# Model trunk with state-space scan, gated feed-forwards and forget-gate attention

A Trainium2 kernel in raw Bass, and a series of changes to it. Each change is traced through the code, then its result is given.

Ten phases stream weight units from HBM: SP loads each unit into one of two `raw` slots, ScalarE copies its high part into `w_high`, the Vector engine subtracts to get `w_low`, and the PE multiplies both parts against a split activation. A strip of units fills one half of `acc`, which the Vector engine reduces and then scales, adds to `x` or gates, according to the phase's `kind`. Between phases the PE, ScalarE and Vector engine run a state-space scan (`s5`), a forget gate and attention; the Pool engine sums squares for the norms and stages attention operands. Counting semaphores order everything: `raw_loaded`, `w_high_done`, `w_split` and `weights_used` pass units along, `strip_reduced` frees accumulator halves, and `scaled`, `x_updated` and `x_split` publish results.

## The inputs

The reference program's inputs, by name, type and shape:

~~~text
x: float32 [1, 256, 2048]
a_norm: float32 [1, 2048]
a_w_in: float32 [1, 2048, 2048]
a_lambda_re: float32 [1, 128, 64]
a_lambda_im: float32 [1, 128, 64]
a_log_step: float32 [1, 128]
a_b_re: float32 [1, 128, 64, 16]
a_b_im: float32 [1, 128, 64, 16]
a_c_re: float32 [1, 128, 16, 64]
a_c_im: float32 [1, 128, 16, 64]
a_d: float32 [1, 128, 16]
a_w_glu: float32 [1, 2048, 4096]
kv_norm: float32 [2048]
w_k: float32 [2048, 2048]
w_v: float32 [2048, 2048]
w_f: float32 [2048, 16]
b_f: float32 [16]
b_norm: float32 [1, 2048]
b_w_q: float32 [1, 2048, 2048]
b_w_o: float32 [1, 2048, 2048]
ffn_norm: float32 [2, 2048]
ffn_w_up: float32 [2, 2048, 11264]
ffn_conv_w: float32 [2, 3, 5632]
ffn_conv_b: float32 [2, 5632]
ffn_w_down: float32 [2, 5632, 2048]
final_norm: float32 [2048]
~~~

## The kernel

This version passes the check below. Parts that the changes do not touch are left out, as marked.

~~~python
from contextlib import ExitStack
import concourse.bass as bass
from concourse import mybir
ALU = mybir.AluOpType
ACT = mybir.ActivationFunctionType
AX_X = mybir.AxisListType.X
F32 = mybir.dt.float32
F32R = mybir.dt.float32r
I32 = mybir.dt.int32
P = 128
D_MODEL = 2048
SEQ = 256
D_FF = 5632
HEADS = 16
HEAD_DIM = 128
CONV_WIDTH = 3
NORM_EPS = 1e-6
STATE = 64
GROUP = 16
KT = D_MODEL // P
FT = D_FF // P
PAIRS = D_MODEL // GROUP // 2
UNIT_KT = 4
STRIP = 512
CHUNK = 64
CHUNKS = SEQ // CHUNK
SCALE = float(HEAD_DIM) ** -0.5
MASKED = -3.0e38
GAIN_A, GAIN_FFN0, GAIN_KV, GAIN_B, GAIN_FFN1, GAIN_FINAL = range(6)
class Phase:
    units = strips = scale_strips = fin_strips = up_strips = 0
    def __init__(self, kind, strips, kc, w, w0=0, norm=0, gain=None, layer=None, mul=1.0):
        self.kind, self.strips, self.kc = kind, strips, kc
        self.w, self.w0 = w, w0
        self.norm = norm
        self.gain = gain
        self.layer = layer
        self.mul = mul
        self.src = self.dst = None
        self.unit0, self.strip0 = Phase.units, Phase.strips
        self.scale0, self.fin0, self.up0 = Phase.scale_strips, Phase.fin_strips, Phase.up_strips
        Phase.units += strips * kc
        Phase.strips += strips
        Phase.scale_strips += strips * (kind == "scale")
        Phase.fin_strips += strips * (kind in ("glu", "fin"))
        Phase.up_strips += strips * (kind == "up")
class Chain:
    def __init__(self, eng, sem):
        self.eng, self.sem, self.base, self.local = eng, sem, 0, 0
    def step(self, ins):
        ins.then_inc(self.sem, 1)
        self.local += 1
    def wait(self):
        self.eng.wait_ge(self.sem, self.base + self.local)
    def enter(self, i, per):
        self.saved, self.base, self.local = self.base + self.local, self.base + self.local + i * per, 0
    def leave(self, rounds, per):
        assert self.local == per, (self.local, per)
        self.base, self.local = self.saved + rounds * per, 0
def trunk(nc, xT, gains, w_in, w_glu, w_k, w_v, w_f, b_f, w_q, w_o, w_up, w_down, conv, skip_d,
          lam, log_step, b_in, c_out, out):
    Phase.units = Phase.strips = Phase.scale_strips = Phase.up_strips = 0
    Phase.fin_strips = 4
    n_ffn_units = D_FF * 2 // STRIP * 4
    WIN = Phase("scale", 4, 4, w=w_in, w0=0, norm=1)
    GLU = Phase("glu", 8, 4, w=w_glu, w0=0, norm=0, gain=GAIN_FFN0)
    UP0 = Phase("up", 22, 4, w=w_up, w0=0, norm=2, layer=0)
    DOWN0 = Phase("fin", 4, 11, w=w_down, w0=0, norm=0, gain=GAIN_KV)
    KEY = Phase("scale", 4, 4, w=w_k, w0=0, norm=3)
    VAL = Phase("scale", 4, 4, w=w_v, w0=0, norm=0)
    QRY = Phase("scale", 4, 4, w=w_q, w0=0, norm=0)
    WO = Phase("fin", 4, 4, w=w_o, w0=0, norm=0, gain=GAIN_FFN1)
    UP1 = Phase("up", 22, 4, w=w_up, w0=n_ffn_units, norm=4, layer=1)
    DOWN1 = Phase("fin", 4, 11, w=w_down, w0=44, norm=0, gain=GAIN_FINAL)
    PHASES = [WIN, GLU, UP0, DOWN0, KEY, VAL, QRY, WO, UP1, DOWN1]
    with ExitStack() as ctx:
        def sb(name, shape, dt=F32, stack=ctx):
            return stack.enter_context(nc.sbuf_tensor(name, shape, dt))
        def sem(name):
            return ctx.enter_context(nc.semaphore(name))
        acc = ctx.enter_context(nc.psum_tensor("acc", [P, 2, 4, 512], F32))
        x = sb("x", [P, KT, SEQ])
        raw = sb("raw", [P, 2, UNIT_KT, STRIP])
        w_high = sb("w_high", [P, 2, UNIT_KT, STRIP], F32R)
        w_low = sb("w_low", [P, 2, UNIT_KT, STRIP], F32R)
        reduced = sb("reduced", [P, 4, SEQ])
        xg = sb("xg", [P, 4, SEQ])
        square_sum = sb("square_sum", [P, SEQ])
        rstd = sb("rstd", [P, SEQ])
        ones = sb("ones", [P, P])
        ident = sb("ident", [P, P])
        eps = sb("eps", [P, 1])
        g_sb = sb("g_sb", [P, 6, KT])
        conv_sb = sb("conv_sb", [P, 2, CONV_WIDTH + 1, FT])
        d_sb = sb("d_sb", [P, KT])
# ... lines 96 to 128 left out
            st0 = sb("st0", [P, CHUNK, 2, PAIRS], F32, s)
        with ExitStack() as s:
            xq = sb("xq", [P, KT, 2, SEQ], F32R, s)
            kT = sb("kT", [P, HEADS, SEQ], F32, s)
            vT = sb("vT", [P, HEADS, SEQ], F32, s)
            qT = sb("qT", [P, HEADS, SEQ], F32, s)
            c16 = sb("c16", [HEADS, 5, SEQ], F32, s)
            mask = sb("mask", [P, 3 * P], F32, s)
        with ExitStack() as s:
            os_ = sb("os", [P, HEADS, 2, SEQ], F32R, s)
        hs = sb("hs", [P, FT, 2, SEQ], F32R)
        pr = reduced[:].rearrange("p b t -> p (b t)")[:, 0:6 * P].rearrange("p (b k) -> p b k", b=2)
        pt = xg[:].rearrange("p b t -> p (b t)")[:, 0:6 * P].rearrange("p (b k) -> p b k", b=2)
        e16 = sb("e16", [HEADS, HEADS])
        cq = sb("cq", [P, 2, HEADS])
        negmax = sb("negmax", [P, 2, 2])
        row_sum = sb("row_sum", [P, 2, 2])
        row_inv = sb("row_inv", [P, 2, 2])
        WIN.src, GLU.src, UP0.src, DOWN0.src = xs, ys, xs, hs
        KEY.src, VAL.src, QRY.src, WO.src, UP1.src, DOWN1.src = xs, xs, xq, os_, xs, hs
        WIN.dst, KEY.dst, VAL.dst, QRY.dst = u, kT, vT, qT
        QRY.mul = SCALE
        x_loaded = [sem(f"x_loaded{c}") for c in range(4)]
        params_loaded = sem("params_loaded")
        raw_loaded = [sem("raw_loaded0"), sem("raw_loaded1")]
        w_high_done = sem("w_high_done")
        w_split = sem("w_split")
        weights_used = sem("weights_used")
        strip_reduced = sem("strip_reduced")
        scaled = sem("scaled")
        sigmoid_done = sem("sigmoid_done")
        glu_done = sem("glu_done")
        x_updated = sem("x_updated")
        gained = sem("gained")
        x_high = sem("x_high")
        x_split = sem("x_split")
        squares_summed = sem("squares_summed")
        norm_summed = sem("norm_summed")
        root_done = sem("root_done")
        rstd_done = sem("rstd_done")
        gate_scaled = sem("gate_scaled")
        value_scaled = sem("value_scaled")
        conv_started = sem("conv_started")
# ... lines 172 to 217 left out
        def reach(eng, s, count):
            if isinstance(count, int) and count <= 0:
                return
            eng.wait_ge(s, count)
        def pairs_of_strips(eng, ph, body, chain=None, per=0, peel=1):
            for s in range(2 * peel):
                body(s, s % 2)
# ... lines 225 to 236 left out
        def units_through(ph, s):
            return 2 + ph.unit0 + (s + 1) * ph.kc
# ... lines 239 to 253 left out
        def _(sp):
            for c in range(4):
                sp.dma_start(x[:, 4 * c:4 * c + 4], xT[:, 4 * c:4 * c + 4]).then_inc(x_loaded[c], 16)
            for ph in PHASES:
                with sp.Fori(0, ph.strips * ph.kc // 2) as i:
                    for slot in range(2):
                        sp.wait_ge(w_split, i * 2 + (ph.unit0 + slot + 1))
                        sp.dma_start(raw[:, slot].rearrange("p k n -> p (k n)"),
                                     ph.w[bass.ds(i * 2 + (ph.w0 + slot), 1)].rearrange("o p n -> (o p) n")
                                     ).then_inc(raw_loaded[slot], 16)
            for c in range(4):
# ... lines 265 to 268 left out
        def _(pe):
            pe.sem_inc(weights_used, 2)
            pe.wait_ge(consts_done, 2)
            def unit(ph, s, par, c, last_bank_wait=None):
                n = ph.unit0 + s * ph.kc + c
                slot = (par * ph.kc + c) % 2
                pe.wait_ge(w_split, n + 3)
                for k in range(UNIT_KT):
                    for m in range(4):
                        if last_bank_wait and c == 0 and k == 0 and m == 3:
                            pe.wait_ge(*last_bank_wait)
                        kt = c * UNIT_KT + k
                        cols = slice(m * P, (m + 1) * P)
                        first, last = kt == 0, kt == ph.kc * UNIT_KT - 1
                        pe.matmul(acc[:, par, m, :], w_high[:, slot, k, cols],
                                  ph.src[:, kt].rearrange("p h t -> p (h t)"),
                                  start=first, stop=last, skip_group_check=True)
                        mm = pe.matmul(acc[:, par, m, 0:SEQ], w_low[:, slot, k, cols],
                                       ph.src[:, kt, 0], start=False, stop=last,
                                       skip_group_check=True)
                mm.then_inc(weights_used, 1)
            def input_ready(ph, c):
                if ph is WIN:
                    pe.wait_ge(x_split, c + 1)
                elif ph is GLU:
                    pe.wait_ge(y_split, c + 1)
                elif ph is UP0 or ph is UP1:
                    before = GLU if ph is UP0 else WO
                    per = before.strips // 4
                    pe.wait_ge(x_split, before.fin0 + per * (c + 1))
                elif ph is DOWN0 or ph is DOWN1:
                    before = UP0 if ph is DOWN0 else UP1
                    pe.wait_ge(hidden_split, before.up0 + 2 * (c + 1))
                elif ph is KEY:
                    pe.wait_ge(x_split, DOWN0.fin0 + c + 1)
                elif ph is QRY:
                    pe.wait_ge(xq_split, c + 1)
                elif ph is WO:
                    pe.wait_ge(o_split, 4 * c + 4)
            def phase(ph):
                def strip(s, par, first=False, wait3=None):
                    pe.wait_ge(strip_reduced, ph.strip0 + s + 1)
                    for c in range(ph.kc):
                        if first:
                            input_ready(ph, c)
                        unit(ph, s, par, c, wait3)
                strip(0, 0, True)
                if ph.norm:
                    pe.wait_ge(strip_reduced, ph.strip0 + 2)
                    fin_before = {1: 4, 2: GLU.fin0 + 8, 3: DOWN0.fin0 + 4, 4: WO.fin0 + 4}[ph.norm]
                    pe.wait_ge(squares_summed, fin_before)
                    pe.matmul(acc[:, 1, 3, 0:SEQ], ones[:], square_sum[:], start=True, stop=True
                              ).then_inc(norm_summed, 1)
                    strip(1, 1, False, (root_done, ph.norm))
                else:
                    strip(1, 1)
                rest = ph.strips // 2 - 1
                if rest == 1:
                    strip(2, 0)
                    strip(3, 1)
                else:
                    with pe.Fori(0, rest) as i:
                        strip(i * 2 + 2, 0)
                        strip(i * 2 + 3, 1)
            def s5():
                fills = [0]
                def begin():
                    k = fills[0]
                    if k < 2:
                        pe.wait_ge(strip_reduced, WIN.strips + 1 + k)
                    else:
                        pe.wait_ge(s5_evacuated, k - 1)
                    fills[0] += 1
                    return k % 2
                pe.wait_ge(b_bar_ready, 1)
                for f in range(2):
                    par = begin()
                    for j in range(16):
# ... lines 347 to 351 left out
                def inputs(c):
                    tok = slice(c * CHUNK, (c + 1) * CHUNK)
                    for grp in range(4):
                        par = begin()
                        for m in range(4):
                            mt = grp * 4 + m
                            for ri in range(2):
                                for j in range(4):
                                    rows = slice(32 * j, 32 * j + 32)
                                    col = (m * 2 + ri) * CHUNK
                                    ins = pe.matmul(acc[:, par, j, col:col + CHUNK],
                                                    bt[rows, mt, ri, :], u[rows, mt, tok],
                                                    start=True, stop=True)
                        ins.then_inc(s5_filled, 1)
                def outputs(c):
                    tok = slice(c * CHUNK, (c + 1) * CHUNK)
                    st = (st0, st1)[c % 2]
                    par = begin()
                    pe.wait_ge(scanned, c + 1)
                    for mt in range(KT):
                        cols = slice((mt % 8) * CHUNK, (mt % 8 + 1) * CHUNK)
                        pe.matmul(acc[:, par, mt // 8, cols], dg[:, mt, :], u[:, mt, tok],
                                  start=True, stop=False, skip_group_check=True)
                        for j in range(4):
                            for ri in range(2):
                                ins = pe.matmul(acc[32 * j:32 * j + 32, par, mt // 8, cols],
                                                cb[:, ri, 4 * mt + j].rearrange("p g c -> p (g c)"),
                                                st[:, :, ri, 4 * mt + j], start=False,
                                                stop=(ri == 1), skip_group_check=True)
                    ins.then_inc(s5_filled, 1)
                pe.wait_ge(s5_evacuated, 2)
                pe.wait_ge(scaled, WIN.strips)
                inputs(0)
                inputs(1)
                pe.wait_ge(s5_mats_ready, 2)
                outputs(0)
                for c in range(2, CHUNKS):
                    inputs(c)
                    outputs(c - 1)
                outputs(CHUNKS - 1)
                pe.wait_ge(s5_evacuated, fills[0])
            def forget_gate():
                pe.wait_ge(strip_reduced, VAL.strip0 + VAL.strips + 1)
                for kt in range(KT):
                    ins = pe.matmul(acc[0:HEADS, 0, 0, :], wf_sb[:, kt, :],
                                    xs[:, kt].rearrange("p h t -> p (h t)").bitcast(F32),
                                    start=(kt == 0), stop=(kt == KT - 1))
                ins.then_inc(gate_logits, 1)
                pe.wait_ge(gate_taken, 1)
            def attention():
                pe.wait_ge(strip_reduced, QRY.strip0 + QRY.strips + 2)
                pe.wait_ge(c_ready, 1)
                for qb in range(2):
# ... lines 405 to 408 left out
                def scores(h, b):
                    pe.wait_ge(head_staged, h + 1)
                    if not isinstance(h, int) or h >= 2:
                        pe.wait_ge(max_done, h - 1)
                        pe.wait_ge(v_taken, h - 1)
                    s_bank = acc[:, b, 0]
                    pe.matmul(s_bank[:, 0:P], q_st[:, b, 0:P], kT[:, bass.ds(h, 1), 0:P].rearrange("p o t -> p (o t)"),
                              start=True, stop=False)
                    pe.matmul(s_bank[:, 0:P], ones[0:HEADS, :], ck_st[:, b, 0:P], start=False, stop=True)
                    pe.matmul(s_bank[:, P:3 * P], q_st[:, b, P:2 * P],
                              kT[:, bass.ds(h, 1), :].rearrange("p o t -> p (o t)"), start=True, stop=False)
                    pe.matmul(s_bank[:, P:3 * P], ones[0:HEADS, :], ck_st[:, b, :], start=False, stop=True
                              ).then_inc(scores_done, 1)
                    pe.transpose(acc[:, b, 1, 0:P], v_st[:, b, 0:P], ident[:])
                    pe.transpose(acc[:, b, 1, P:2 * P], v_st[:, b, P:2 * P], ident[:]).then_inc(v_turned, 1)
                def mix(h, b):
# ... lines 425 to 429 left out
                    pe.wait_ge(v_taken, h + 1)
                    if not isinstance(h, int) or h >= 2:
                        pe.wait_ge(o_split, h - 1)
                    pe.matmul(acc[:, b, 3, 0:SEQ], v_tok[:, b, 0:P], pt[:, b, 0:SEQ], start=True, stop=False,
                              skip_group_check=True)
                    pe.matmul(acc[:, b, 3, P:SEQ], v_tok[:, b, P:SEQ], pt[:, b, SEQ:3 * P], start=False,
                              stop=True, skip_group_check=True).then_inc(o_done, 1)
                scores(0, 0)
                scores(1, 1)
# ... lines 439 to 445 left out
                pe.wait_ge(o_split, HEADS)
            phase(WIN)
            s5()
            phase(GLU)
            phase(UP0)
            phase(DOWN0)
            phase(KEY)
            phase(VAL)
            forget_gate()
            phase(QRY)
            attention()
            phase(WO)
            phase(UP1)
            phase(DOWN1)
            pe.wait_ge(squares_summed, DOWN1.fin0 + DOWN1.strips)
            pe.wait_ge(strip_reduced, DOWN1.strip0 + DOWN1.strips + 2)
            pe.matmul(acc[:, 1, 3, 0:SEQ], ones[:], square_sum[:], start=True, stop=True).then_inc(norm_summed, 1)
        @block.scalar
        def _(act):
            for dst, src in ((g_sb, gains), (conv_sb, conv), (d_sb, skip_d), (wf_sb, w_f), (bf_sb, b_f),
                             (b_nat, b_in), (c_nat, c_out)):
                act.dma_start(dst[:], src).then_inc(params_loaded, 16)
            for ri in range(2):
                act.dma_start(scr[:, ri], lam[:, ri]).then_inc(params_loaded, 16)
            for g2 in range(2):
                act.dma_start(scr[64 * g2:64 * g2 + 64, 2],
                              log_step[g2:g2 + 1, :].to_broadcast([64, PAIRS])).then_inc(params_loaded, 16)
            def high(ph, s, par, c):
                n = ph.unit0 + s * ph.kc + c
                slot = (par * ph.kc + c) % 2
                act.wait_ge(raw_loaded[slot], loads(ph, s, par, c))
                act.wait_ge(weights_used, n + 1)
                act.activation(w_high[:, slot], raw[:, slot], ACT.Copy).then_inc(w_high_done, 1)
            def loads(ph, s, par, c):
                return (s - par) * (8 * ph.kc) + 16 * ((ph.unit0 + par * ph.kc + c) // 2 + 1)
            def rms_root(n):
                act.wait_ge(norm_summed, n)
                act.activation(rstd[:], acc[:, 1, 3, 0:SEQ], ACT.Sqrt, bias=eps[:], scale=1.0 / D_MODEL
                               ).then_inc(root_done, 1)
            def fin_high(n, tile, nt):
                act.wait_ge(gained, n + 1)
                act.activation(xs[:, bass.ds(tile, nt), 0, :], xg[:, 0:nt], ACT.Copy).then_inc(x_high, 1)
            def epilogue(ph, s, slot):
                if ph.kind == "glu":
                    if slot == 0:
                        act.wait_ge(strip_reduced, ph.strip0 + s + 3)
                        act.activation(value[:], reduced[:, 2:4], ACT.Sigmoid).then_inc(sigmoid_done, 1)
                    if slot == 2:
                        fin_high(ph.fin0 + s, s * 2, 2)
                elif ph.kind == "fin":
                    if slot == 1 and ph is not DOWN1:
                        fin_high(ph.fin0 + s, s * 4, 4)
                elif ph.kind == "up":
                    n = ph.up0 + s
                    if slot == 1:
                        act.wait_ge(gate_scaled, n + 1)
                        reach(act, hidden_ready, n)
                        for j in range(2):
                            ins = act.activation(conv_acc[:, j], gate[:, j, 2:SEQ + 2], ACT.Identity,
                                                 bias=conv_sb[:, ph.layer, 3, bass.ds(s * 2 + j, 1)],
                                                 scale=conv_sb[:, ph.layer, 2, bass.ds(s * 2 + j, 1)])
                        ins.then_inc(conv_started, 1)
                    if slot == 2:
# ... lines 509 to 513 left out
            def phase(ph, before):
                def strip(s, par, prev):
                    for c in range(ph.kc):
                        if ph.norm and isinstance(s, int) and s == 1 and c == 1:
                            rms_root(ph.norm)
                        high(ph, s, par, c)
                        if 1 <= c <= 3:
                            prev(c - 1)
                def body(s, par):
                    first = isinstance(s, int) and s == 0
                    strip(s, par, before if first else (lambda slot: epilogue(ph, s - 1, slot)))
                pairs_of_strips(act, ph, body)
                return lambda slot: epilogue(ph, ph.strips - 1, slot)
            def s5():
                for f in range(2):
# ... lines 529 to 535 left out
                def inputs(c):
                    st = (st0, st1)[c % 2]
                    for grp in range(4):
                        par = fills[0] % 2
                        fills[0] += 1
                        act.wait_ge(s5_filled, fills[0])
                        for j in range(4):
                            q0 = grp * 16 + j
                            dst = st[:, :, :, q0:q0 + 13:4].rearrange("p t r m -> p m r t")
                            ins = act.activation(dst, acc[:, par, j].rearrange(
                                "p (m r t) -> p m r t", m=4, r=2), ACT.Copy)
                        ins.then_inc(s5_evacuated, 1)
                def outputs(c):
                    par = fills[0] % 2
                    fills[0] += 1
                    act.wait_ge(s5_filled, fills[0])
                    for half in range(2):
                        ins = act.activation(u[:, 8 * half:8 * half + 8, c * CHUNK:(c + 1) * CHUNK],
                                             acc[:, par, half].rearrange("p (m t) -> p m t", m=8),
                                             ACT.Gelu_apprx_tanh)
                    ins.then_inc(s5_evacuated, 1)
# ... lines 557 to 567 left out
            def log_sigmoid():
                act.wait_ge(abs_ready, 1)
                act.activation(c16[:, 2], c16[:, 3], ACT.Exp, scale=-1.0).then_inc(soft_done, 1)
                act.wait_ge(abs_ready, 2)
                act.activation(c16[:, 3], c16[:, 4], ACT.Ln).then_inc(soft_done, 1)
# ... lines 573 to 576 left out
                def front(h, b):
                    act.wait_ge(v_turned, h + 1)
                    if not isinstance(h, int) or h >= 2:
                        act.wait_ge(o_done, h - 1)
                    act.activation(v_tok[:, b], acc[:, b, 1, 0:SEQ], ACT.Copy).then_inc(v_taken, 1)
                    act.wait_ge(max_done, h + 1)
                    for j, cols in ((0, slice(0, P)), (1, slice(P, 3 * P))):
                        ins = act.activation(pr[:, b, cols], pr[:, b, cols], ACT.Exp, bias=negmax[:, b, j:j + 1],
                                             accum_out=row_sum[:, b, j:j + 1])
                    ins.then_inc(exp_done, 1)
                def back(h, b):
                    act.wait_ge(probs_turned, h + 1)
                    act.activation(pt[:, b], acc[:, b, 2, 0:3 * P], ACT.Copy).then_inc(probs_taken, 1)
                    act.wait_ge(o_done, h + 1)
                    act.activation(os_[:, bass.ds(h, 1), 0, :].rearrange("p o t -> p (o t)"),
                                   acc[:, b, 3, 0:SEQ], ACT.Copy).then_inc(o_high, 1)
# ... lines 593 to 606 left out
            act.activation(scr[:, 10], scr[:, 9], ACT.Sin).then_inc(trig_done, 1)
            prev = phase(WIN, lambda slot: None)
            def after_win(slot, prev=prev):
                prev(slot)
                if slot == 0:
                    s5()
            prev = phase(GLU, after_win)
            prev = phase(UP0, prev)
            prev = phase(DOWN0, prev)
            prev = phase(KEY, prev)
            def after_key(slot, prev=prev):
                prev(slot)
                act.wait_ge(xq_gained, slot + 1)
                act.activation(xq[:, 4 * slot:4 * slot + 4, 0, :], xg[:], ACT.Copy).then_inc(xq_high, 1)
                if slot == 2:
                    act.wait_ge(xq_gained, 4)
                    act.activation(xq[:, 12:16, 0, :], xg[:], ACT.Copy).then_inc(xq_high, 1)
            prev = phase(VAL, after_key)
            def after_value(slot, prev=prev):
                prev(slot)
                if slot == 0:
                    log_sigmoid()
            prev = phase(QRY, after_value)
            def after_query(slot, prev=prev):
                prev(slot)
                if slot == 0:
                    attention()
            prev = phase(WO, after_query)
            prev = phase(UP1, prev)
            prev = phase(DOWN1, prev)
            rms_root(5)
        @block.vector
        def _(dve):
            dve.sem_inc(w_split, 2)
            dve.sem_inc(strip_reduced, 2)
            dve.sem_inc(scan_step, 2)
            dve.sem_inc(x_updated, 4)
            chain = Chain(dve, dve_chain)
            def low(ph, s, par, c):
                n = ph.unit0 + s * ph.kc + c
                slot = (par * ph.kc + c) % 2
                dve.wait_ge(w_high_done, n + 1)
                dve.tensor_tensor(w_low[:, slot], raw[:, slot], w_high[:, slot].bitcast(F32), ALU.subtract
                                  ).then_inc(w_split, 1)
            def rms_inverse(n):
                dve.wait_ge(root_done, n)
                dve.reciprocal(rstd[:], rstd[:]).then_inc(rstd_done, 1)
                dve.wait_ge(rstd_done, n)
            def all_rows(ap, k):
                return ap.unsqueeze(1).to_broadcast([P, k, SEQ])
            def reduce_strip(ph, s, par):
                dve.wait_ge(weights_used, units_through(ph, s))
                reduced_free(dve, ph, s)
                dve.tensor_reduce(reduced[:], acc[:, par].rearrange("p b (h t) -> p b t h", h=2), AX_X, ALU.add
                                  ).then_inc(strip_reduced, 1)
                dve.wait_ge(strip_reduced, ph.strip0 + s + 3)
            def gain(n, tile, nt, which):
                if n is not None:
                    dve.wait_ge(x_updated, n + 1)
                for j in range(nt):
                    ins = dve.tensor_scalar(xg[:, j], x[:, bass.ds(tile + j, 1)].rearrange("p o t -> p (o t)"),
                                            g_sb[:, which, bass.ds(tile + j, 1)], None, ALU.mult)
                return ins
            def fin_low(n, tile, nt):
                dve.wait_ge(x_high, n + 1)
                dve.tensor_tensor(xs[:, bass.ds(tile, nt), 1, :], xg[:, 0:nt],
                                  xs[:, bass.ds(tile, nt), 0, :].bitcast(F32), ALU.subtract).then_inc(x_split, 1)
            def epilogue(ph, s, par, slot):
                if ph.kind == "scale" and slot == 0:
                    reduce_strip(ph, s, par)
                    dst = ph.dst[:, bass.ds(s * 4, 4)]
                    if ph.mul == 1.0:
                        ins = dve.tensor_tensor(dst, reduced[:], all_rows(rstd[:], 4), ALU.mult)
                    else:
                        ins = dve.scalar_tensor_tensor(dst, reduced[:], ph.mul, all_rows(rstd[:], 4),
                                                       ALU.mult, ALU.mult)
                    ins.then_inc(scaled, 1)
                elif ph.kind == "glu":
                    n = ph.fin0 + s
                    if slot == 0:
                        reduce_strip(ph, s, par)
                    if slot == 1:
# ... lines 689 to 691 left out
                        tiles = x[:, bass.ds(s * 2, 2)]
                        dve.tensor_tensor(tiles, tiles, reduced[:, 0:2], ALU.add).then_inc(x_updated, 1)
                        dve.wait_ge(x_split, n)
                        gain(n, s * 2, 2, ph.gain).then_inc(gained, 1)
                    if slot == 2:
                        fin_low(n, s * 2, 2)
                elif ph.kind == "fin":
                    n = ph.fin0 + s
                    if slot == 0:
                        reduce_strip(ph, s, par)
                        tiles = x[:, bass.ds(s * 4, 4)]
                        dve.tensor_tensor(tiles, tiles, reduced[:], ALU.add).then_inc(x_updated, 1)
                        if ph is not DOWN1:
                            dve.wait_ge(x_split, n)
                            gain(n, s * 4, 4, ph.gain).then_inc(gained, 1)
                    if slot == 2 and ph is not DOWN1:
                        fin_low(n, s * 4, 4)
                elif ph.kind == "up":
                    n = ph.up0 + s
                    if slot == 0:
                        reduce_strip(ph, s, par)
# ... lines 713 to 715 left out
                    if slot == 2:
                        dve.wait_ge(conv_started, n + 1)
                        for tap, order in ((1, 0), (0, 1)):
                            for j in range(2):
                                ins = dve.scalar_tensor_tensor(
                                    conv_acc[:, j], gate[:, j, tap:tap + SEQ],
                                    conv_sb[:, ph.layer, tap, bass.ds(s * 2 + j, 1)], conv_acc[:, j],
                                    ALU.mult, ALU.add)
                                if tap == 1:
# ... lines 725 to 728 left out
            def phase(ph, before):
                def strip(s, par, prev):
                    for c in range(ph.kc):
                        low(ph, s, par, c)
                        if 1 <= c <= 3:
                            if c == 1 and ph.norm and isinstance(s, int) and s == 1:
                                rms_inverse(ph.norm)
                            prev(c - 1)
                def body(s, par):
                    first = isinstance(s, int) and s == 0
                    strip(s, par, before if first else (lambda slot: epilogue(ph, s - 1, 1 - par, slot)))
                pairs_of_strips(dve, ph, body, chain, 4 if ph.kind == "up" else 0)
                return lambda slot: epilogue(ph, ph.strips - 1, 1, slot)
            def s5():
                ops = [0]
                def op(out_ap, a, b, alu):
                    dve.wait_ge(scan_step, base[0] + ops[0] + 1)
                    dve.tensor_tensor(out_ap, a, b, alu).then_inc(scan_step, 1)
                    ops[0] += 1
# ... lines 748 to 752 left out
                def step(prev, cur):
                    hs_ = [slice(0, half), slice(half, PAIRS)]
                    for h in range(2):
                        op(p4v[:, h], a4[:, :, :, hs_[h]],
                           prev[:, :, hs_[h]].unsqueeze(1).to_broadcast([P, 2, 2, half]), ALU.mult)
                    for h in range(2):
                        op(t2v[:, h], p4v[:, h, :, 0], p4v[:, h, :, 1], ALU.add)
                    for h in range(2):
                        op(cur[:, :, hs_[h]], cur[:, :, hs_[h]], t2v[:, h], ALU.add)
                def at(st, t):
                    return st[:, bass.ds(t, 1)].rearrange("p o r q -> p (o r) q")
                carry = xg[:, 1, 0:2 * PAIRS].rearrange("p (o q) -> p o q", o=2)
                UNROLL = 7
# ... lines 766 to 786 left out
            def forget_gate():
# ... lines 788 to 796 left out
                dve.wait_ge(soft_done, 1)
                dve.tensor_scalar(c16[:, 4], c16[:, 2], 1.0, None, ALU.add).then_inc(abs_ready, 1)
                dve.wait_ge(abs_ready, 2)
                chain.step(dve.tensor_scalar(c16[:, 1], c16[:, 4], -1.0, 2.0 ** -24, ALU.add, ALU.max))
# ... lines 801 to 816 left out
                chain.wait()
                dve.tensor_scalar(c16[:, 0], c16[:, 1], -1.0, None, ALU.mult).then_inc(c_ready, 1)
            def attention():
                dve.wait_ge(cq_taken, 1)
# ... lines 821 to 833 left out
                def back(h, b):
                    dve.wait_ge(exp_done, h + 1)
                    chain.step(dve.reciprocal(row_inv[:, b], row_sum[:, b]))
                    chain.wait()
                    for qb, cols in ((0, slice(0, P)), (1, slice(P, 3 * P))):
                        ins = dve.tensor_scalar(pr[:, b, cols], pr[:, b, cols], row_inv[:, b, qb:qb + 1], None,
                                                ALU.mult)
                    ins.then_inc(probs_ready, 1)
                def last(h, b):
                    dve.wait_ge(o_high, h + 1)
                    head = bass.ds(h, 1)
                    dve.tensor_tensor(os_[:, head, 1, :].rearrange("p o t -> p (o t)"), acc[:, b, 3, 0:SEQ],
                                      os_[:, head, 0, :].rearrange("p o t -> p (o t)").bitcast(F32), ALU.subtract
                                      ).then_inc(o_split, 1)
# ... lines 848 to 863 left out
            for c in range(4):
                dve.wait_ge(x_loaded[c], 16)
                if c:
                    dve.wait_ge(x_split, c)
                gain(None, 4 * c, 4, GAIN_A).then_inc(gained, 1)
                fin_low(c, 4 * c, 4)
            dve.wait_ge(disc_ready, 1)
# ... lines 871 to 875 left out
            def after_win(slot, prev=prev):
                prev(slot)
                if slot == 0:
                    s5()
# ... lines 880 to 883 left out
            def after_key(slot, prev=prev):
                prev(slot)
                def part(c):
                    if c:
                        dve.wait_ge(xq_split, c)
                    else:
                        dve.wait_ge(x_split, DOWN0.fin0 + DOWN0.strips)
                    gain(None, 4 * c, 4, GAIN_B).then_inc(xq_gained, 1)
                    dve.wait_ge(xq_high, c + 1)
                    dve.tensor_tensor(xq[:, 4 * c:4 * c + 4, 1, :], xg[:],
                                      xq[:, 4 * c:4 * c + 4, 0, :].bitcast(F32), ALU.subtract).then_inc(xq_split, 1)
# ... lines 895 to 898 left out
            def after_value(slot, prev=prev):
                prev(slot)
                if slot == 0:
                    forget_gate()
            prev = phase(QRY, after_value)
            def after_query(slot, prev=prev):
                prev(slot)
                if slot == 0:
                    attention()
# ... lines 908 to 911 left out
            rms_inverse(5)
            dve.wait_ge(x_updated, DOWN1.fin0 + DOWN1.strips)
            for c in range(4):
                for j in range(4):
# ... lines 916 to 920 left out
        def _(pool):
            chain = Chain(pool, pool_chain)
            def do(ins):
                chain.step(ins)
                chain.wait()
            def tt(o, a, b, alu):
                do(pool.tensor_tensor(o, a, b, alu))
            def ts(o, a, s1, op0, s2=None, op1=None):
                do(pool.tensor_scalar(o, a, s1, s2, op0, op1) if op1 else pool.tensor_scalar(o, a, s1, None, op0))
            chain.step(pool.memset(ident[:], 0.0))
# ... lines 931 to 936 left out
            def add_squares(tile, nt):
                for j in range(0, nt, 2):
                    tiles = x[:, bass.ds(tile + j, 2)]
                    tt(square[:], tiles, tiles, ALU.mult)
                    tt(square_sum[:], square_sum[:], square[:, 0], ALU.add)
                    if j == nt - 2:
                        chain.wait()
                        pool.tensor_tensor(square_sum[:], square_sum[:], square[:, 1], ALU.add
                                           ).then_inc(squares_summed, 1)
                    else:
                        tt(square_sum[:], square_sum[:], square[:, 1], ALU.add)
# ... lines 948 to 953 left out
            LR, LI, LS = (scr[:, k] for k in range(3))
            T = [scr[:, k] for k in range(30)]
            pool.wait_ge(params_loaded, 16 * 11)
            MAGIC = 1.5 * 2.0 ** 23
            LN2_HI, LN2_LO = 0.693359375, -2.12194440e-4
            PI = 3.141592653589793
            TAU_1, TAU_2 = 6.28125, 0.0019350051879882812
            TAU_3 = 2 * PI - TAU_1 - TAU_2
            def exp_poly(o, r, tmp):
                coef = [1 / 5040, 1 / 720, 1 / 120, 1 / 24, 1 / 6, 0.5, 1.0, 1.0]
                ts(o, r, coef[0], ALU.mult, coef[1], ALU.add)
                for a in coef[2:]:
                    tt(tmp, o, r, ALU.mult)
                    ts(o, tmp, a, ALU.add)
            def exp_reduce(o_r, o_k, z, tmp):
                ts(tmp, z, -87.0, ALU.max, 88.0, ALU.min)
                ts(o_k, tmp, 1 / 0.6931471805599453, ALU.mult, MAGIC, ALU.add)
                ts(o_k, o_k, -MAGIC, ALU.add)
                ts(o_r, o_k, -LN2_HI, ALU.mult)
                tt(o_r, o_r, tmp, ALU.add)
                ts(tmp, o_k, -LN2_LO, ALU.mult)
                tt(o_r, o_r, tmp, ALU.add)
# ... lines 976 to 1015 left out
            def wide(ap):
                return ap.unsqueeze(2).to_broadcast([P, PAIRS, GROUP])
# ... lines 1018 to 1039 left out
            def clear_squares(n):
                pool.wait_ge(norm_summed, n)
                do(pool.memset(square_sum[:], 0.0))
            def squares(ph, nt, per):
                def body(s, par):
                    pool.wait_ge(x_updated, ph.fin0 + s + 1)
                    reach(pool, squares_summed, ph.fin0 + s)
                    add_squares(s * nt, nt)
                pairs_of_strips(pool, ph, body, chain, per)
            def up(ph):
                def body(s, par):
                    n = ph.up0 + s
                    if isinstance(s, int) and s == 0:
                        pool.wait_ge(rstd_done, ph.norm)
                    pool.wait_ge(strip_reduced, ph.strip0 + s + 3)
                    reach(pool, hidden_split, n)
# ... lines 1056 to 1069 left out
            squares(DOWN0, 4, 2 * 5)
            pool.wait_ge(scaled, KEY.scale0 + 1)
            do(pool.memset(mask[:], 0.0))
            for cols, base in ((slice(0, P), 0), (slice(P, 3 * P), P)):
# ... lines 1074 to 1079 left out
            pool.wait_ge(c_ready, 1)
            pool.wait_ge(scaled, QRY.scale0 + QRY.strips)
            def stage(h, b):
                if not isinstance(h, int) or h >= 2:
                    pool.wait_ge(v_turned, h - 1)
                head = bass.ds(h, 1)
                chain.step(pool.tensor_copy(q_st[:, b], qT[:, head].rearrange("p o t -> p (o t)")))
                chain.step(pool.tensor_copy(v_st[:, b], vT[:, head].rearrange("p o t -> p (o t)")))
                pool.tensor_tensor(ck_st[:, b], c16[:, 0], e16[:, head].to_broadcast([HEADS, SEQ]), ALU.mult
                                   ).then_inc(head_staged, 1)
# ... lines 1090 to 1104 left out
def kernel(**inputs):
# ... lines 1106 to 1109 left out
    def plain(w):
        k, n = w.shape
        return np.ascontiguousarray(w.reshape(k // 512, 4, P, n // 512, 512).transpose(3, 0, 2, 1, 4)
                                    ).reshape(-1, P, 2048)
    def paired(w):
        k, n = w.shape
        return np.ascontiguousarray(w.reshape(k // 512, 4, P, 2, n // 512, 256).transpose(4, 0, 2, 1, 3, 5)
                                    ).reshape(-1, P, 2048)
    def columns(v):
        return v.reshape(-1, P).T
# ... lines 1120 to 1145 left out
    args = [nc.dram_tensor(n, v.shape, F32, kind="ExternalInput").ap() for n, v in arrays.items()]
    names = list(arrays)
    by = dict(zip(names, args))
    o = nc.dram_tensor("out", (P, KT, SEQ), F32, kind="ExternalOutput").ap()
# ... lines 1150 to 1154 left out
~~~

## The check

Each version is built for the chip and then run in the instruction-level simulator with its race detector on. The run must end, and the outputs must be finite and agree with the reference within bounds. A version can fail by a data race (a PSUM bank conflict among them), a semaphore race, a deadlock, NaN or inf, wrong values, a read of memory that it has not written, or a refusal by the build. The simulator fills memory that was never written with NaN and refuses most reads of bytes that still belong to an earlier tile.

## Change 1, to the kernel above

~~~diff
--- before.py
+++ after.py
@@ -147,7 +147,7 @@
         WIN.src, GLU.src, UP0.src, DOWN0.src = xs, ys, xs, hs
         KEY.src, VAL.src, QRY.src, WO.src, UP1.src, DOWN1.src = xs, xs, xq, os_, xs, hs
         WIN.dst, KEY.dst, VAL.dst, QRY.dst = u, kT, vT, qT
-        QRY.mul = SCALE
+        WIN.mul, KEY.mul, VAL.mul, QRY.mul = 1.0, 1.0, 1.0, SCALE
         x_loaded = [sem(f"x_loaded{c}") for c in range(4)]
         params_loaded = sem("params_loaded")
         raw_loaded = [sem("raw_loaded0"), sem("raw_loaded1")]
@@ -312,17 +312,20 @@
                         if first:
                             input_ready(ph, c)
                         unit(ph, s, par, c, wait3)
-                strip(0, 0, True)
                 if ph.norm:
+                    strip(0, 0, True)
                     pe.wait_ge(strip_reduced, ph.strip0 + 2)
                     fin_before = {1: 4, 2: GLU.fin0 + 8, 3: DOWN0.fin0 + 4, 4: WO.fin0 + 4}[ph.norm]
                     pe.wait_ge(squares_summed, fin_before)
                     pe.matmul(acc[:, 1, 3, 0:SEQ], ones[:], square_sum[:], start=True, stop=True
                               ).then_inc(norm_summed, 1)
                     strip(1, 1, False, (root_done, ph.norm))
+                    done = 1
                 else:
+                    strip(0, 0, True)
                     strip(1, 1)
-                rest = ph.strips // 2 - 1
+                    done = 1
+                rest = ph.strips // 2 - done
                 if rest == 1:
                     strip(2, 0)
                     strip(3, 1)
@@ -661,8 +664,7 @@
                                   ).then_inc(strip_reduced, 1)
                 dve.wait_ge(strip_reduced, ph.strip0 + s + 3)
             def gain(n, tile, nt, which):
-                if n is not None:
-                    dve.wait_ge(x_updated, n + 1)
+                dve.wait_ge(x_updated, n + 1) if n is not None else None
                 for j in range(nt):
                     ins = dve.tensor_scalar(xg[:, j], x[:, bass.ds(tile + j, 1)].rearrange("p o t -> p (o t)"),
                                             g_sb[:, which, bass.ds(tile + j, 1)], None, ALU.mult)
~~~

The change writes out the default `mul` of three phases, moves `strip(0, 0, True)` into both branches of the PE's `phase`, names the count `done`, and turns the `if` in `gain` into a conditional expression. Two things are to be checked: whether every phase still issues strip 0 exactly once and ahead of the `norm_summed` matmul, and whether `gain` emits its `x_updated` wait exactly when `n` is not None.

In the new text one `strip(0, 0, True)` is the first line under `if ph.norm:`, one is the first line under `else:`, and none stands above the `if`. WIN, UP0, KEY and UP1 have `norm` 1 to 4: they issue strip 0 into `acc[:, 0]`, then the `ones` matmul into `acc[:, 1, 3, 0:SEQ]`, then strip 1. The other six issue strip 0, then strip 1. `done` is 1 in both branches, so `rest` is 1, 3 or 10 for 4, 8 or 22 strips. Strip 0 is issued once everywhere and ahead of the `norm_summed` matmul. The three written `mul` values equal the default `mul=1.0`, so WIN, KEY and VAL take the `tensor_tensor` arm.

In `gain`, the call `dve.wait_ge(x_updated, n + 1)` is evaluated, and so emitted, only when `n is not None`; its value is thrown away. GLU passes n from `ph.fin0` = 4. `x_updated` starts at 4, so n + 1 = 5 is reached by strip 0's own add to `x`. With None nothing is emitted. Every engine receives the same instructions in the same order.

Verdict: it passes the check.

Result: the version passed the check.

## Change 2, to the kernel above

~~~diff
--- before.py
+++ after.py
@@ -29,14 +29,8 @@
 GAIN_A, GAIN_FFN0, GAIN_KV, GAIN_B, GAIN_FFN1, GAIN_FINAL = range(6)
 class Phase:
     units = strips = scale_strips = fin_strips = up_strips = 0
-    def __init__(self, kind, strips, kc, w, w0=0, norm=0, gain=None, layer=None, mul=1.0):
+    def __init__(self, kind, strips, kc, **extra):
         self.kind, self.strips, self.kc = kind, strips, kc
-        self.w, self.w0 = w, w0
-        self.norm = norm
-        self.gain = gain
-        self.layer = layer
-        self.mul = mul
-        self.src = self.dst = None
         self.unit0, self.strip0 = Phase.units, Phase.strips
         self.scale0, self.fin0, self.up0 = Phase.scale_strips, Phase.fin_strips, Phase.up_strips
         Phase.units += strips * kc
@@ -44,6 +38,7 @@
         Phase.scale_strips += strips * (kind == "scale")
         Phase.fin_strips += strips * (kind in ("glu", "fin"))
         Phase.up_strips += strips * (kind == "up")
+        self.__dict__.update(extra)
 class Chain:
     def __init__(self, eng, sem):
         self.eng, self.sem, self.base, self.local = eng, sem, 0, 0
@@ -62,16 +57,16 @@
     Phase.units = Phase.strips = Phase.scale_strips = Phase.up_strips = 0
     Phase.fin_strips = 4
     n_ffn_units = D_FF * 2 // STRIP * 4
-    WIN = Phase("scale", 4, 4, w=w_in, w0=0, norm=1)
-    GLU = Phase("glu", 8, 4, w=w_glu, w0=0, norm=0, gain=GAIN_FFN0)
-    UP0 = Phase("up", 22, 4, w=w_up, w0=0, norm=2, layer=0)
-    DOWN0 = Phase("fin", 4, 11, w=w_down, w0=0, norm=0, gain=GAIN_KV)
-    KEY = Phase("scale", 4, 4, w=w_k, w0=0, norm=3)
-    VAL = Phase("scale", 4, 4, w=w_v, w0=0, norm=0)
-    QRY = Phase("scale", 4, 4, w=w_q, w0=0, norm=0)
-    WO = Phase("fin", 4, 4, w=w_o, w0=0, norm=0, gain=GAIN_FFN1)
-    UP1 = Phase("up", 22, 4, w=w_up, w0=n_ffn_units, norm=4, layer=1)
-    DOWN1 = Phase("fin", 4, 11, w=w_down, w0=44, norm=0, gain=GAIN_FINAL)
+    WIN = Phase("scale", 4, 4, w=w_in, w0=0, norm=1, name="w_in")
+    GLU = Phase("glu", 8, 4, w=w_glu, w0=0, norm=0, gain=GAIN_FFN0, name="glu")
+    UP0 = Phase("up", 22, 4, w=w_up, w0=0, norm=2, layer=0, name="up0")
+    DOWN0 = Phase("fin", 4, 11, w=w_down, w0=0, norm=0, gain=GAIN_KV, name="down0")
+    KEY = Phase("scale", 4, 4, w=w_k, w0=0, norm=3, name="k")
+    VAL = Phase("scale", 4, 4, w=w_v, w0=0, norm=0, name="v")
+    QRY = Phase("scale", 4, 4, w=w_q, w0=0, norm=0, name="q")
+    WO = Phase("fin", 4, 4, w=w_o, w0=0, norm=0, gain=GAIN_FFN1, name="w_o")
+    UP1 = Phase("up", 22, 4, w=w_up, w0=n_ffn_units, norm=4, layer=1, name="up1")
+    DOWN1 = Phase("fin", 4, 11, w=w_down, w0=44, norm=0, gain=GAIN_FINAL, name="down1")
     PHASES = [WIN, GLU, UP0, DOWN0, KEY, VAL, QRY, WO, UP1, DOWN1]
     with ExitStack() as ctx:
         def sb(name, shape, dt=F32, stack=ctx):
@@ -147,7 +142,7 @@
         WIN.src, GLU.src, UP0.src, DOWN0.src = xs, ys, xs, hs
         KEY.src, VAL.src, QRY.src, WO.src, UP1.src, DOWN1.src = xs, xs, xq, os_, xs, hs
         WIN.dst, KEY.dst, VAL.dst, QRY.dst = u, kT, vT, qT
-        QRY.mul = SCALE
+        WIN.mul, KEY.mul, VAL.mul, QRY.mul = 1.0, 1.0, 1.0, SCALE
         x_loaded = [sem(f"x_loaded{c}") for c in range(4)]
         params_loaded = sem("params_loaded")
         raw_loaded = [sem("raw_loaded0"), sem("raw_loaded1")]
@@ -477,7 +472,10 @@
                 act.wait_ge(weights_used, n + 1)
                 act.activation(w_high[:, slot], raw[:, slot], ACT.Copy).then_inc(w_high_done, 1)
             def loads(ph, s, par, c):
-                return (s - par) * (8 * ph.kc) + 16 * ((ph.unit0 + par * ph.kc + c) // 2 + 1)
+                pair = (s - par) if not isinstance(s, int) else s - par
+                if isinstance(s, int):
+                    return 16 * ((ph.unit0 + s * ph.kc + c) // 2 + 1)
+                return pair * (8 * ph.kc) + 16 * ((ph.unit0 + par * ph.kc + c) // 2 + 1)
             def rms_root(n):
                 act.wait_ge(norm_summed, n)
                 act.activation(rstd[:], acc[:, 1, 3, 0:SEQ], ACT.Sqrt, bias=eps[:], scale=1.0 / D_MODEL
@@ -661,8 +659,7 @@
                                   ).then_inc(strip_reduced, 1)
                 dve.wait_ge(strip_reduced, ph.strip0 + s + 3)
             def gain(n, tile, nt, which):
-                if n is not None:
-                    dve.wait_ge(x_updated, n + 1)
+                dve.wait_ge(x_updated, n + 1) if n is not None else None
                 for j in range(nt):
                     ins = dve.tensor_scalar(xg[:, j], x[:, bass.ds(tile + j, 1)].rearrange("p o t -> p (o t)"),
                                             g_sb[:, which, bass.ds(tile + j, 1)], None, ALU.mult)
~~~

The change lets `Phase` take its attributes as keywords without defaults, adds names, sets `mul` on four phases, splits `loads` by the type of `s`, and rewrites the `if` in `gain`. Two things are to be checked: whether every attribute read from a phase, such as `mul`, `gain` or `layer`, is set on that phase, and whether both returns of `loads` give the `raw_loaded` count of the unit's own load.

All ten constructor calls pass `w`, `w0` and `norm`, and `self.__dict__.update(extra)` stores them; `kind`, `strips`, `kc` and the counters are set in `__init__`. `ph.gain` is read under "glu" and "fin", and GLU, DOWN0, WO and DOWN1 pass it. `ph.layer` is read under "up", and UP0 and UP1 pass it. `ph.mul` and `ph.dst` are read under "scale", and the assignments give both to WIN, KEY, VAL and QRY. `src` is assigned to all ten. These reads all find their attribute.

SP's load of unit n goes to slot n % 2, since every `unit0` is even, and is that slot's load number n // 2 + 1. The Trainium skill's page "DMA: Bandwidth & Descriptors" says only the full 16 means landed, so unit n needs 16 * (n // 2 + 1). An integer `s` returns exactly this. For a loop `s`, s - par is even and contributes (s - par) * kc / 2 loads, which is `pair * (8 * ph.kc)` in increments. Both returns name the unit's own load.

Verdict: it passes the check.

Result: the version passed the check.

## Change 3, on top of change 2

~~~diff
--- before.py
+++ after.py
@@ -307,17 +307,20 @@
                         if first:
                             input_ready(ph, c)
                         unit(ph, s, par, c, wait3)
-                strip(0, 0, True)
                 if ph.norm:
+                    strip(0, 0, True)
                     pe.wait_ge(strip_reduced, ph.strip0 + 2)
                     fin_before = {1: 4, 2: GLU.fin0 + 8, 3: DOWN0.fin0 + 4, 4: WO.fin0 + 4}[ph.norm]
                     pe.wait_ge(squares_summed, fin_before)
                     pe.matmul(acc[:, 1, 3, 0:SEQ], ones[:], square_sum[:], start=True, stop=True
                               ).then_inc(norm_summed, 1)
                     strip(1, 1, False, (root_done, ph.norm))
+                    done = 1
                 else:
+                    strip(0, 0, True)
                     strip(1, 1)
-                rest = ph.strips // 2 - 1
+                    done = 1
+                rest = ph.strips // 2 - done
                 if rest == 1:
                     strip(2, 0)
                     strip(3, 1)
@@ -659,7 +662,8 @@
                                   ).then_inc(strip_reduced, 1)
                 dve.wait_ge(strip_reduced, ph.strip0 + s + 3)
             def gain(n, tile, nt, which):
-                dve.wait_ge(x_updated, n + 1) if n is not None else None
+                if n is not None:
+                    dve.wait_ge(x_updated, n + 1)
                 for j in range(nt):
                     ins = dve.tensor_scalar(xg[:, j], x[:, bass.ds(tile + j, 1)].rearrange("p o t -> p (o t)"),
                                             g_sb[:, which, bass.ds(tile + j, 1)], None, ALU.mult)
~~~

The change moves `strip(0, 0, True)` into both branches of the PE's `phase`, names the subtracted count `done`, and writes the `x_updated` wait in `gain` as an `if` statement. Two things are to be checked: whether each phase issues strip 0 exactly once, before the `norm_summed` matmul where there is one, and whether `rest` still covers exactly the strips after the first two.

After the diff `strip(0, 0, True)` appears twice in `phase`, once as the first line of each branch, and no call precedes `if ph.norm:`. A phase takes one branch. In WIN, UP0, KEY and UP1 the order is strip 0 on `acc[:, 0]`, the waits on `strip_reduced` and `squares_summed`, the matmul that raises `norm_summed`, then strip 1, whose bank 3 waits on `root_done`. In the other six strip 0 is followed by strip 1. Strip 0 is thus issued once, ahead of the norm matmul.

`done` is 1 in either branch and counts the pair already issued. Four strips give `rest` 1 and the direct calls for strips 2 and 3. GLU's 8 give 3 trips, strips 2 to 7; the 22 of UP0 and UP1 give 10 trips, strips 2 to 21. DOWN0 then consumes 4 * 11 = 44 units, and SP loads 22 * 2 = 44. No strip is missed or repeated.

The `if` in `gain` emits the `x_updated` wait for every `n` except None, as the conditional expression it replaces does.

Verdict: it passes the check.

Result: the version passed the check.

## Change 4, on top of change 3

~~~diff
--- before.py
+++ after.py
@@ -475,10 +475,7 @@
                 act.wait_ge(weights_used, n + 1)
                 act.activation(w_high[:, slot], raw[:, slot], ACT.Copy).then_inc(w_high_done, 1)
             def loads(ph, s, par, c):
-                pair = (s - par) if not isinstance(s, int) else s - par
-                if isinstance(s, int):
-                    return 16 * ((ph.unit0 + s * ph.kc + c) // 2 + 1)
-                return pair * (8 * ph.kc) + 16 * ((ph.unit0 + par * ph.kc + c) // 2 + 1)
+                return (s - par) * (8 * ph.kc) + 16 * ((ph.unit0 + par * ph.kc + c) // 2 + 1)
             def rms_root(n):
                 act.wait_ge(norm_summed, n)
                 act.activation(rstd[:], acc[:, 1, 3, 0:SEQ], ACT.Sqrt, bias=eps[:], scale=1.0 / D_MODEL
@@ -662,8 +659,7 @@
                                   ).then_inc(strip_reduced, 1)
                 dve.wait_ge(strip_reduced, ph.strip0 + s + 3)
             def gain(n, tile, nt, which):
-                if n is not None:
-                    dve.wait_ge(x_updated, n + 1)
+                dve.wait_ge(x_updated, n + 1) if n is not None else None
                 for j in range(nt):
                     ins = dve.tensor_scalar(xg[:, j], x[:, bass.ds(tile + j, 1)].rearrange("p o t -> p (o t)"),
                                             g_sb[:, which, bass.ds(tile + j, 1)], None, ALU.mult)
~~~

The change replaces the two-way computation in `loads` by one formula for integer and loop-variable `s`, and writes the conditional wait in `gain` as an expression. Two things are to be checked: whether the formula gives the `raw_loaded` count of the unit's own load for every `s`, including phases with `kc` of 11, and whether `gain` still waits on `x_updated` whenever `n` is given.

Unit n = `unit0 + s * kc + c` needs its slot's load number n // 2 + 1, because each phase's `unit0` is even and SP alternates slots 0 and 1. The awaited count is 16 * (n // 2 + 1). Write s = 2q + par. Then n // 2 = q * kc + (unit0 + par * kc + c) // 2, since 2q * kc is even. Times 16, the first part is (s - par) * 8 * kc, the formula's first term; the rest is its second.

For DOWN0, `unit0` is 136 and `kc` 11. Strip 3, par 1, c 0 is unit 169, so 16 * 85 = 1360. The formula gives 2 * 88 + 16 * (147 // 2 + 1) = 176 + 1184 = 1360, and the slot is 11 % 2 = 1, matching the odd unit. For integer `s` it equals the removed return, and for a loop `s` it is the line already used. `high` waits for its own load throughout.

In `gain`, evaluating `dve.wait_ge(x_updated, n + 1)` is what emits the wait, and the test `n is not None` guards it. An `n` of 4 or a loop expression is not None, so the wait stands.

Verdict: it passes the check.

Result: the version passed the check.

## Change 5, on top of change 2

~~~diff
--- before.py
+++ after.py
@@ -315,9 +315,12 @@
                     pe.matmul(acc[:, 1, 3, 0:SEQ], ones[:], square_sum[:], start=True, stop=True
                               ).then_inc(norm_summed, 1)
                     strip(1, 1, False, (root_done, ph.norm))
+                    done = 1
                 else:
+                    strip(0, 0, True)
                     strip(1, 1)
-                rest = ph.strips // 2 - 1
+                    done = 1
+                rest = ph.strips // 2 - done
                 if rest == 1:
                     strip(2, 0)
                     strip(3, 1)
~~~

The change adds a `strip(0, 0, True)` call to the `else` branch of the PE's `phase` and replaces the constant subtracted in `rest` by a variable `done`, set to 1 in both branches. Two things are to be checked: whether a phase with `norm` 0 issues strip 0 exactly once, and whether `weights_used` rises by one per loaded unit, as the waits in `high` and `reduce_strip` count it.

`strip(0, 0, True)` still stands above `if ph.norm:`, and a second copy now opens `else:`. GLU is the first phase with `norm` 0; its `unit0` is 16 and `kc` 4. The PE runs units 16 to 19 and then 16 to 19 again, while SP, ScalarE and the Vector engine prepare each unit once.

`weights_used` starts at 2 and is 18 after WIN. ScalarE's `high` for unit 20 uses slot (1 * 4 + 0) % 2 = 0 and waits for 21, which the first pass of unit 18 supplies. The second pass opens with unit 16, also slot 0, and its wait for weights is `w_split` 19. The PE's furthest wait is 22, from unit 19: 2 plus the subtractions of units 0 to 19, each behind its own `w_high_done`. That orders ScalarE's writes through unit 19. Nothing orders unit 20's write to `w_high[:, 0]` against the PE's second read of it: a data race.

`reduce_strip` of strip 0 also passes at 22, the count after the first pass, so it can run during the second pass, but the Vector engine reaches it after `low` of unit 21, behind unit 20's write.

Verdict: it fails with a data race.

Result: the version failed with a data race.

~~~text
RaceCondition: Single-core race (core 0)
READ(w_high) without proper synchronization with prior op WRITE(w_high) which is Activation instruction #123, but this READ is only synchronized with Activation instructions through #122.
Prior Instruction I-10450 : ACT Activation wait:S[weights_used]>=21 out=[dt.float32r@w_high_set:[[4096, 128], [1, 2048]]] in=[dt.float32@raw_set:[[4096, 128], [1, 2048]], 0, 1, 0] func=ActivationFunctionType.Copy  update:S[w_high_done]++1
Current Instruction I-2172 :  PE Matmult wait:S[w_split]>=19 out=[dt.float32@acc_set:[[4096, 128], [1, 512]]] in=[dt.float32r@ys_set:[[8192, 128], [1, 512]], dt.float32r@w_high_set:[[4096, 128], [1, 128]]] start_tensor_calc=True stop_tensor_calc=False tile_size=(128, 128) tile_position=(0, 0) 
~~~

## Change 6, to the kernel above

~~~diff
--- before.py
+++ after.py
@@ -320,9 +320,12 @@
                     pe.matmul(acc[:, 1, 3, 0:SEQ], ones[:], square_sum[:], start=True, stop=True
                               ).then_inc(norm_summed, 1)
                     strip(1, 1, False, (root_done, ph.norm))
+                    done = 1
                 else:
+                    strip(0, 0, True)
                     strip(1, 1)
-                rest = ph.strips // 2 - 1
+                    done = 1
+                rest = ph.strips // 2 - done
                 if rest == 1:
                     strip(2, 0)
                     strip(3, 1)
@@ -380,7 +383,6 @@
                                                 stop=(ri == 1), skip_group_check=True)
                     ins.then_inc(s5_filled, 1)
                 pe.wait_ge(s5_evacuated, 2)
-                pe.wait_ge(scaled, WIN.strips)
                 inputs(0)
                 inputs(1)
                 pe.wait_ge(s5_mats_ready, 2)
~~~

The change adds a `strip(0, 0, True)` call to the `else` branch of the PE's `phase`, names the count `done`, and removes the `scaled` wait before `inputs(0)` in the PE's `s5`. Two things are to be checked: whether a phase with `norm` 0 issues strip 0 exactly once, and whether another wait orders the matmuls of `inputs` after the Vector engine's last write of `u`.

`strip(0, 0, True)` remains above `if ph.norm:` and a copy opens `else:`, so a phase with `norm` 0 issues strip 0 twice, reading weight slots again after `weights_used` has released them. That is one fault. The first such phase is GLU, and the PE's program is `phase(WIN)`, `s5()`, `phase(GLU)`; WIN has `norm` 1, so `s5` is met first.

`u` is `WIN.dst`. For WIN's strip 3 the Vector engine's `tensor_reduce` takes `strip_reduced` from 5 to 6; the next `tensor_tensor` writes `u[:, 12:16]` and raises `scaled` to 4. In `s5`, `begin` waits for `strip_reduced` 5 and 6, which shows the reduction done but not the multiply behind it. `s5_evacuated` counts accumulator halves copied out; ScalarE's copies in `inputs` wait on `s5_filled`, which the PE raises. The multiply signals through `scaled`, whose wait is deleted.

Group 3 of `inputs(0)` is fill 5. It waits for `s5_evacuated` 4, and its first matmul reads `u[rows, mt, tok]` at mt 12, the first tile of strip 3. That read is unordered with the write: a data race on `u`.

Verdict: it fails with a data race.

Result: the version failed with a data race.

~~~text
RaceCondition: Single-core race (core 0)
READ(u) without proper synchronization with prior op WRITE(u) which is DVE instruction #50, but this READ is only synchronized with DVE instructions through #49.
Prior Instruction I-11612 : DVE TensorTensor wait:S[strip_reduced]>=6 out=[dt.float32@u_set+3072:[[4096, 128], [1, 1024]]] in=[dt.float32@reduced_set:[[1024, 128], [1, 1024]], dt.float32@rstd_set:[[256, 128], [0, 4], [1, 256]]] op=AluOpType.mult  update:S[scaled]++1
Current Instruction I-1017 :  PE Matmult wait:S[s5_evacuated]>=4 out=[dt.float32@acc_set+2048:[[4096, 128], [1, 64]]] in=[dt.float32@u_set+3072:[[4096, 32], [1, 64]], dt.float32@bt_set+3072:[[4096, 32], [1, 128]]] start_tensor_calc=True stop_tensor_calc=True tile_size=(32, 128) tile_position=(0, 0) 
~~~
